# A change to a kernel

A Trainium2 kernel in raw Bass. Each change is traced through the code before it is run; then its result is given, and at the end why.

## The inputs

From the reference program:

~~~python
D_MODEL = 1024
BATCH = 1
SEQ = 512
DEPTH = 2
CHUNK = 64
SUB = 8
EPS = 1e-6
D_FF = 4 * D_MODEL
HALF_MIX = D_MODEL // 2
HG_DK = 128
HG_HEADS = HALF_MIX // 128
HG_DV = HALF_MIX // HG_HEADS
HG_KD = HG_HEADS * HG_DK
HG_VD = HG_HEADS * HG_DV
GLA_HEADS = HALF_MIX // 128
GLA_DV = HALF_MIX // GLA_HEADS
GLA_DK = GLA_DV // 2
GLA_KD = GLA_HEADS * GLA_DK
GLA_VD = GLA_HEADS * GLA_DV
GLA_GATE_RANK = 16
GLA_GATE_TEMP = 16.0
EVEN_SPLITS = (HG_KD, HG_KD, HG_VD, HG_VD, GLA_KD, GLA_KD, GLA_VD, GLA_VD, GLA_GATE_RANK)
EVEN_IN = 2 * HG_KD + 2 * HG_VD + 2 * GLA_KD + 2 * GLA_VD + GLA_GATE_RANK
EVEN_MIX = HG_VD + GLA_VD
MLA_HEADS = D_MODEL // 128
MLA_Q_RANK = 3 * D_MODEL // 8
MLA_KV_RANK = D_MODEL // 4
MLA_NOPE = 128
MLA_ROPE = 64
MLA_V = 128
ODD_SPLITS = (MLA_Q_RANK, MLA_KV_RANK, MLA_ROPE)
ODD_IN = MLA_Q_RANK + MLA_KV_RANK + MLA_ROPE
ROPE_THETA = 10000.0
Q_BLOCK = 128
MAX_POS_OFFSET = 8192
N_EVEN = (DEPTH + 1) // 2
N_ODD = DEPTH // 2
def setup_inputs(seed: int = 0) -> dict:
    key = jax.random.key(seed)
    ks = jax.random.split(key, 18)
    f32 = jnp.float32
    def dense(k, shape):
        return jax.random.normal(k, shape, f32) * shape[-2] ** -0.5
    def gain(k, shape):
        return 1.0 + 0.02 * jax.random.normal(k, shape, f32)
    x = jax.random.normal(ks[0], (BATCH, SEQ, D_MODEL), f32)
    offset = jax.random.randint(ks[1], (BATCH, 1), 0, MAX_POS_OFFSET, dtype=jnp.int32)
    positions = offset + jnp.arange(SEQ, dtype=jnp.int32)[None, :]
    return {
        'x': x,
        'positions': positions,
        'norm_gains': gain(ks[2], (DEPTH, 4, D_MODEL)),
        'ev_w_in': dense(ks[3], (N_EVEN, D_MODEL, EVEN_IN)),
        'hg_lb_table': 0.5 * jax.random.normal(ks[4], (N_EVEN + 1, HG_KD), f32),
        'gla_w_gate': dense(ks[5], (N_EVEN, GLA_GATE_RANK, GLA_KD)),
        'gla_b_gate': 0.1 * jax.random.normal(ks[6], (N_EVEN, GLA_KD), f32),
        'hg_out_norm': gain(ks[7], (N_EVEN, HG_DV)),
        'gla_out_norm': gain(ks[8], (N_EVEN, GLA_DV)),
        'ev_w_out': dense(ks[9], (N_EVEN, EVEN_MIX, D_MODEL)),
        'od_w_in': dense(ks[10], (N_ODD, D_MODEL, ODD_IN)),
        'mla_q_norm': gain(ks[11], (N_ODD, MLA_Q_RANK)),
        'mla_w_uq': dense(ks[12], (N_ODD, MLA_Q_RANK, MLA_HEADS * (MLA_NOPE + MLA_ROPE))),
        'mla_kv_norm': gain(ks[13], (N_ODD, MLA_KV_RANK)),
        'mla_w_ukv': dense(ks[14], (N_ODD, MLA_KV_RANK, MLA_HEADS * (MLA_NOPE + MLA_V))),
        'od_w_out': dense(ks[15], (N_ODD, MLA_HEADS * MLA_V, D_MODEL)),
        'mlp_w1': dense(ks[16], (DEPTH, D_MODEL, D_FF)),
        'mlp_w2': dense(ks[17], (DEPTH, D_FF, D_MODEL)),
    }
def setup_inputs(seed=0):
    import zlib
    import numpy as np
    out = dict(_drawn_inputs(seed))
    spreads = {}
    factors = {'hg_out_norm': 5.228, 'gla_out_norm': 5.345, 'mla_q_norm': 8.0, 'mla_kv_norm': 4.675}
    for name, (base, spread) in spreads.items():
        noise = np.random.default_rng([zlib.crc32(name.encode()), seed]).standard_normal(out[name].shape)
        drawn = base * np.exp(spread * noise) if base else spread * noise
        out[name] = __import__('jax').numpy.asarray(drawn.astype(out[name].dtype))
    for name, factor in factors.items():
        out[name] = (out[name] * factor).astype(out[name].dtype)
    return out
~~~

## The kernel

This version passes the check below. Parts that the changes do not touch are left out, as marked.

~~~python
from contextlib import ExitStack
import concourse.bass as bass
from concourse import mybir
ALU = mybir.AluOpType
ACT = mybir.ActivationFunctionType
F32 = mybir.dt.float32
F32R = mybir.dt.float32r
I32 = mybir.dt.int32
AX_X = mybir.AxisListType.X
P = 128
T = 512
D = 1024
KD = D // P
# ... lines 14 to 16 left out
EPS = 1e-6
EXP_MAX = -87.0
HEADS = 4
GLA_DK = 64
GATE_RANK = 16
# ... lines 22 to 24 left out
Q_RANK_T, KV_RANK_T = 3, 2
MLA_HEADS = 8
NOPE, ROPE, VDIM = 128, 64, 128
SCALE = float(NOPE + ROPE) ** -0.5
MASKED = -1e30
HQ, HF, HI, HG, GQ, GK, GV, GR, GA = 0, 512, 1024, 1536, 2048, 2304, 2560, 3072, 3584
V_LB, V_BG, V_HGN, V_GLN, V_QN, V_KVN, V_ROWS = 64, 72, 74, 75, 76, 79, 81
STAGE, SPLIT = 2, 4
# ... lines 33 to 35 left out
PI_IN = 3.1415925
def trunk(nc, x, positions, norm_gains, ev_w_in, hg_lb_table, gla_w_gate, gla_b_gate, hg_out_norm,
          gla_out_norm, ev_w_out, od_w_in, mla_q_norm, mla_w_uq, mla_kv_norm, mla_w_ukv, od_w_out,
          mlp_w1, mlp_w2, rope_const, out):
    PACKS = [("gla", 0), ("gla", 1), ("hg", 0), ("hg", 1), ("hg", 2), ("hg", 3)]
    HEAD = [4, 5, 6, 7, 0, 1, 2, 3]
    PACK_OF = [0, 0, 1, 1, 2, 3, 4, 5]
    FIRST = [0, 2, 4, 5, 6, 7]
# ... lines 44 to 56 left out
    for st in range(8):
# ... lines 58 to 61 left out
        first = (keys or gates)[:1]
# ... lines 63 to 93 left out
    tile_no = {}
    unit_no = {}
    def add_tile(name, unit=None):
        tile_no[name] = len(tile_no)
# ... lines 98 to 100 left out
        unit_no[name] = len(units)
# ... lines 102 to 107 left out
    add_tile(("ga", 0), add_unit(("ga", 0), [((KD, GATE_RANK), 0, GATE_RANK, rows(w, GA, GA + GATE_RANK))]))
# ... lines 109 to 122 left out
    LATENTS = [3, 4, 0, 1, 2]
    for m in LATENTS:
        add_tile(("oi", m), add_unit(("oi", m), [((KD, P), 0, P, rows(w, m * P, (m + 1) * P))]))
    R0, RH = 5 * P, ROPE // 2
    add_tile(("oi", 5), add_unit(("oi", 5), [((KD, P), c, c + ROPE, rows(w, R0, R0 + ROPE)) for c in (0, ROPE)]))
    add_tile(("oi", 6), add_unit(("oi", 6), [((KD, P), c + d, c + d + RH, rows(w, R0 + RH - d, R0 + 2 * RH - d))
                                             for c in (0, ROPE) for d in (0, RH)]))
    w = mla_w_ukv[0].rearrange("(k p) (h c) -> k p h c", p=P, c=NOPE + VDIM)
    for what, c0 in (("mv", NOPE), ("mk", 0)):
# ... lines 132 to 163 left out
    with ExitStack() as ctx:
        def sb(name, shape, dt=F32, scope=ctx):
            return scope.enter_context(nc.sbuf_tensor(name, shape, dt))
        def sem(name):
            return ctx.enter_context(nc.semaphore(name))
        xT = sb("xT", [P, KD, T])
        h_hi = sb("h_hi", [P, KD, T], F32R)
        h_lo = sb("h_lo", [P, KD, T], F32R)
        a_hi = sb("a_hi", [P, KD, T], F32R)
        a_lo = sb("a_lo", [P, KD, T], F32R)
# ... lines 174 to 186 left out
        tmp = sb("tmp", [P, 2, T])
        rinv = sb("rinv", [P, 2, T])
# ... lines 189 to 207 left out
        with ExitStack() as s3:
            v_tok = sb("v_tok", [P, NT, D], F32, s3)
            kr = sb("kr", [P, T], F32, s3)
            cosd = sb("cosd", [P, T], F32, s3)
            sind = sb("sind", [P, T], F32, s3)
# ... lines 213 to 227 left out
        ms_in, eps_in, r_in = prob[:, 2, :], prob[:, 0, :], prob[:, 1, :]
        bank = [ctx.enter_context(nc.psum_tensor(f"bank{b}", [P, T], F32)) for b in range(2)]
        pp = [ctx.enter_context(nc.psum_tensor(f"pp{b}", [P, 8, P], F32)) for b in range(2)]
        po = ctx.enter_context(nc.psum_tensor("po", [P, T], F32))
        misc = ctx.enter_context(nc.psum_tensor("misc", [P, T], F32))
        s_bank = [pp[0][:, 0:4, :], pp[0][:, 4:8, :], pp[1][:, 0:4, :]]
        s_bank = [v.rearrange("p a b -> p (a b)") for v in s_bank]
# ... lines 235 to 239 left out
        hi_ready, lo_ready = sem("hi_ready"), sem("lo_ready")
        tile_done = sem("tile_done")
# ... lines 242 to 244 left out
        sum_done = [sem(f"sum_done{j}") for j in range(8)]
        ms_ready, y_scaled, x_new, sq_x = sem("ms_ready"), sem("y_scaled"), sem("x_new"), sem("sq_x")
        sq_ready = [sem(f"sq_ready{j}") for j in range(9)]
        sq_used = [sem(f"sq_used{j}") for j in range(9)]
        r_ready = [sem(f"r_ready{j}") for j in range(9)]
        h_f32, h_high, h_ready = sem("h_f32"), sem("h_high"), sem("h_ready")
# ... lines 251 to 259 left out
        sin_arg, sin_ready, qn_ready, qr_ready = sem("sin_arg"), sem("sin_ready"), sem("qn_ready"), sem("qr_ready")
# ... lines 261 to 298 left out
        def wait_bank(eng, n, i=None):
            if i is None:
                if n >= 2:
                    wait_read(eng, n - 2)
            else:
                s, value = read[n - 2]
                eng.wait_ge(s, value + KD * (i - 1))
# ... lines 306 to 326 left out
            def link(self, ins, i=0, per=0):
                self.n += 1
                ins.then_inc(self.sem, 1)
                self.eng.wait_ge(self.sem, self.n + per * i)
# ... lines 331 to 337 left out
        def _(sp):
# ... lines 339 to 345 left out
            def load(u):
                stage_free(u)
                for shape, c0, c1, src in units[u]:
                    size = shape[0] * shape[1]
                    slot = stage[:, u % STAGE, 0:size].rearrange("p (k c) -> p k c", k=shape[0])
# ... lines 351 to 382 left out
        def _(pool):
# ... lines 384 to 419 left out
            def add_squares(j):
                for m in range(1, KD - 1):
                    pool.wait_ge(sq_ready[j], m + 1)
                    if m >= 2:
                        pool.wait_ge(sq_used[j], m - 1)
                    nc.gpsimd.tensor_tensor(acc, acc, square, ALU.add).then_inc(sq_used[j], 1)
            def residual(step):
                if step == 0:
                    pool.wait_ge(x2_ready, KD)
                for k in range(KD):
                    pool.wait_ge(y_scaled, step * KD + k + 1)
                    nc.gpsimd.tensor_tensor(xT[:, k, :], xT[:, k, :], y[:, k, :], ALU.add).then_inc(x_new, 1)
            def square_residual(step):
                pool.wait_ge(x_new, (step + 1) * KD)
                for k in range(KD):
                    ch.link(nc.gpsimd.tensor_tensor(square if k else acc, xT[:, k, :], xT[:, k, :], ALU.mult))
                    if k:
                        ins = nc.gpsimd.tensor_tensor(acc, acc, square, ALU.add)
                        if k < KD - 1:
                            ch.link(ins)
                ins.then_inc(sq_x, 1)
# ... lines 441 to 461 left out
        def _(act):
# ... lines 463 to 473 left out
            def inv_rms(src, width, slot, ready):
                ch.link(nc.scalar.activation(rinv[:, slot, :], src, ACT.Ln, bias=eps[:, 0:1], scale=1.0 / width))
                nc.scalar.activation(rinv[:, slot, :], rinv[:, slot, :], ACT.Exp, scale=-0.5).then_inc(ready, 1)
            def pre_norm(j, xs, hs, split_first=False):
                for k in range(KD):
                    act.wait_ge(x_ready, xs + k + 1)
                    if k >= 2:
                        act.wait_ge(sq_used[j], k - 1)
# ... lines 482 to 484 left out
                act.wait_ge(sq_used[j], KD)
                inv_rms(misc[:, :], D, 0, r_ready[j])
# ... lines 487 to 489 left out
                for k in range(KD):
                    act.wait_ge(h_f32, hs + k + 1)
                    nc.scalar.copy(h_hi[:, k, :], tmp[:, k % 2, :]).then_inc(h_high, 1)
                if split_first:
                    split_high(act, 3)
            def y_square(j, ys, m):
                act.wait_ge(y_ready[j], ys + m + 1)
                if m == 0 and j >= 3:
                    act.wait_ge(sum_done[j - 1], 1)
                if m >= 2:
                    act.wait_ge(sq_used[j], m - 1)
                nc.scalar.activation(acc if m == 0 else square, y[:, m, :], ACT.Square).then_inc(sq_ready[j], 1)
            def post_norm(j):
                if j in (1, 5):
# ... lines 504 to 510 stand in the diff
                for k in range(KD):
                    act.wait_ge(x_new, step * KD + k + 1)
                    nc.scalar.activation(h_hi[:, k, :], xT[:, k, :], ACT.Copy, scale=gain(layer, which, k)).then_inc(h_high, 1)
            def pump(u, i=0):
                split_high(act, u + AHEAD_HI, i)
            nc.scalar.preload_act_table_set("natural_log_exp_and_others")
            act.wait_ge(consts_ready, 4)
            act.wait_ge(vec_ready, 2)
            nc.scalar.activation(lbt[:, 1:3, :], lbt[:, 1:3, :], ACT.Exp).then_inc(vec_ready, 1)
            pre_norm(0, 0, 0, split_first=True)
            n = tile_no[("ga", 0)]
            wait_tile(act, n)
            nc.scalar.copy(ga_t[:, :], bank[n % 2][0:GATE_RANK, :]).then_inc(ga_ready, 1)
            pump(unit_no[("ga", 0)])
            def decay(p, lv):
# ... lines 526 to 530 left out
                if lv < LEVELS:
                    v = halves(d, 64 >> lv)
                    nc.scalar.activation(v[:, :, 0, :], v[:, :, 0, :], ACT.Exp, scale=-s).then_inc(e_ready, 1)
                    nc.scalar.activation(v[:, :, 1, :], v[:, :, 1, :], ACT.Exp, scale=s).then_inc(e_ready, 1)
                elif lv == LEVELS:
                    nc.scalar.activation(d, d, ACT.Exp, scale=-s).then_inc(e_ready, 1)
                    if p >= 2:
                        act.wait_ge(state_ready, p - 1)
                    last = b_sb[:, :].rearrange("p (c j) -> p c j", j=P)[:, :, P - 1]
                    nc.scalar.activation(e_last[:, p % 2, :], last, ACT.Exp, scale=s).then_inc(e_ready, 1)
                else:
                    act.wait_ge(xl_ready, item - 2)
                    nc.scalar.activation(d, b_sb[:, :], ACT.Exp, scale=s).then_inc(e_ready, 1)
            def sigmoid(t, clamped, ready):
# ... lines 545 to 547 left out
                nc.scalar.activation(t, t, ACT.Exp, scale=-1.0).then_inc(ready, 1)
            def evacuate(what, i):
# ... lines 550 to 558 left out
                elif what == "q":
                    scale = 1.0 if PACKS[i][0] == "hg" else GLA_DK ** -0.5
                    nc.scalar.activation(qs[i % 3], ps, ACT.Copy, scale=scale).then_inc(q_ready, 1)
                    if PACKS[i][0] == "hg":
                        act.wait_ge(f_gate, i + 1)
                        nc.scalar.activation(t_f[:, :], t_f[:, :], ACT.Ln).then_inc(f_log, 1)
# ... lines 565 to 572 left out
                elif what == "z":
# ... lines 574 to 580 left out
                    nc.scalar.activation(t_g[:, :], t_g[:, :], ACT.Ln, bias=1.0).then_inc(f_log, 1)
            def head_square(o):
# ... lines 583 to 586 left out
                nc.scalar.activation(sq[:, 0, :], po[:, :], ACT.Square).then_inc(o_sq, 1)
                nc.scalar.activation(sq[:, 1, :], po[:, :], ACT.Copy).then_inc(o_read, 1)
# ... lines 589 to 593 left out
            def head_high(o):
                act.wait_ge(mix_f32, o + 1)
                nc.scalar.copy(a_hi[:, HEAD[o], :], sq[:, 1, :]).then_inc(mix_high, 1)
# ... lines 597 to 615 left out
            def linear_out(name, j):
                for m in range(KD):
                    if m >= 1:
                        y_square(j, 0, m - 1)
                    wait_tile(act, tile_no[(name, m)])
# ... lines 621 to 625 left out
            def mlp(layer, j):
                n0, u0 = tile_no[("mlp", layer, 0, 0)], unit_no[("mlp", layer, 0, 0)]
                def group(i, last):
                    for m in range(2 * KD):
                        n = n0 + m
                        wait_tile(act, n, i)
                        if m < KD:
                            if m >= 2:
                                act.wait_ge(hid_f32[layer], m - 1 + KD * i)
                            nc.scalar.activation(sq[:, m % 2, :], bank[n % 2][:, :], ACT.Relu).then_inc(relu_ready[layer], 1)
                        if not last or m < 2 * KD - AHEAD_HI or layer == 0:
                            pump(u0 + m, i)
                        if m < KD:
                            act.wait_ge(hid_f32[layer], m + 1 + KD * i)
                            nc.scalar.copy(a_hi[:, m, :], tmp[:, m % 2, :]).then_inc(hid_high[layer], 1)
                        elif last and m > KD:
# ... lines 642 to 647 left out
            mlp(0, 3)
            scaled_high(1, 1, 0, 2 * KD)
            for i, m in enumerate(LATENTS):
                n = tile_no[("oi", m)]
                wait_tile(act, n)
                nc.scalar.activation(y[:, m, :], bank[n % 2][:, :], ACT.Copy).then_inc(c_ready, 1)
                act.wait_ge(c_ready, i + 1)
                if i >= 2:
# ... lines 656 to 675 stand in the diff
                        n = tile_no[(what, g, j)]
                        wait_tile(act, n)
                        dst = v_tok[:, j, g * T:(g + 1) * T] if what == "mv" else y[:, 4 * g + j, :]
                        nc.scalar.activation(dst, bank[n % 2][:, :], ACT.Copy).then_inc(
                            vt_ready if what == "mv" else kt_ready, 1)
                    pump(unit_no[(what, g)])
            def q_evacuate(a):
                if a == 1:
                    act.wait_ge(rope_ready, 1)
                for hh in range(2):
                    n = tile_no[("qn", a, hh)]
                    wait_tile(act, n)
                    nc.scalar.activation(qn[:, a % 2, hh, :], bank[n % 2][:, :], ACT.Copy,
                                         scale=SCALE).then_inc(qn_ready, 1)
                pump(unit_no[("qn", a)])
                wait_tile(act, tile_no[("qr", a, 1)])
                pump(unit_no[("qr", a)])
            def att_out(h):
                act.wait_ge(pv_done, h + 1)
                nc.scalar.copy(a_hi[:, h, :], po[:, :]).then_inc(att_high, 1)
            q_evacuate(0)
            for j in range(4 * MLA_HEADS + 2):
                if j % 8 == 0 and j // 8 + 1 < MLA_HEADS // 2:
                    q_evacuate(j // 8 + 1)
                if j < 4 * MLA_HEADS:
                    width = (j % 4 + 1) * P
                    act.wait_ge(nmax_ready, j + 1)
                    nc.scalar.activation(prob[:, j % 3, 0:width], s_bank[j % 3][:, 0:width], ACT.Exp,
# ... lines 704 to 710 left out
            for m in range(2 * NT):
                n = tile_no[("out", m)]
                wait_tile(act, n)
                nc.scalar.activation(y[:, m, :], bank[n % 2][:, :], ACT.Copy).then_inc(out_ready, 1)
        @block.vector
        def _(dve):
# ... lines 717 to 719 left out
            def pre_norm(j, layer, which, hs):
                dve.wait_ge(r_ready[j], 1)
                for k in range(KD + 1):
                    if 2 <= k < KD:
                        dve.wait_ge(h_ready, hs + k - 1)
                    if k < KD:
                        nc.vector.scalar_tensor_tensor(out=tmp[:, k % 2, :], in0=xT[:, k, :], scalar=gain(layer, which, k),
                                                       in1=rinv[:, 0, :], op0=ALU.mult, op1=ALU.mult).then_inc(h_f32, 1)
                    if k >= 1:
                        dve.wait_ge(h_high, hs + k)
                        nc.vector.tensor_tensor(h_lo[:, k - 1, :], tmp[:, (k - 1) % 2, :],
                                                h_hi[:, k - 1, :].bitcast(F32), ALU.subtract).then_inc(h_ready, 1)
                dve.wait_ge(h_ready, hs + KD)
            def scale_output(j, layer, which, after, hs):
                dve.wait_ge(r_ready[j], 1)
                for k in range(KD + 2):
                    if k < KD:
                        nc.vector.scalar_tensor_tensor(out=y[:, k, :], in0=y[:, k, :], scalar=gain(layer, which, k),
                                                       in1=rinv[:, 1, :], op0=ALU.mult, op1=ALU.mult).then_inc(y_scaled, 1)
                    if k >= 2 and after is not None:
                        dve.wait_ge(h_high, hs + k - 1)
                        nc.vector.scalar_tensor_tensor(out=h_lo[:, k - 2, :], in0=xT[:, k - 2, :],
                                                       scalar=gain(*after, k - 2), in1=h_hi[:, k - 2, :].bitcast(F32),
                                                       op0=ALU.mult, op1=ALU.subtract).then_inc(h_ready, 1)
# ... lines 744 to 757 left out
            for k in range(KD):
                n = tile_no[("x", k)]
                wait_tile(dve, n)
                nc.vector.tensor_copy(xT[:, k, :], bank[n % 2][:, :]).then_inc(x_ready, 1)
# ... lines 762 to 765 left out
            wait_tile(dve, tile_no[("ga", 0)])
# ... lines 767 to 817 left out
            def cumulate(p):
                dve.wait_ge(f_log, p + 1)
                dve.wait_ge(f_gate, p + 1)
                for c in range(NT):
                    s = slice(c * P, (c + 1) * P)
                    ins = nc.vector.tensor_tensor_scan(b_sb[:, s], ones[:, :], t_f[:, s], 0.0, ALU.mult, ALU.add)
                ins.then_inc(b_ready, 1)
            def head_gate(o):
# ... lines 826 to 830 left out
                nc.vector.tensor_tensor(sq[:, 1, :], sq[:, 1, :], y[:, o % GATE_SLOTS, :], ALU.mult).then_inc(mix_f32, 1)
# ... lines 832 to 835 left out
            def update_state(p):
# ... lines 837 to 839 left out
                for cc in range(1, NT - 1):
                    ins = nc.vector.scalar_tensor_tensor(
# ... lines 842 to 845 left out
                ins.then_inc(state_ready, 1)
            def group(o, c):
# ... lines 848 to 852 left out
                nc.vector.tensor_tensor(pm, pp[idx % 2][:, 0:PAIRS, :].rearrange("p l t -> p (l t)"),
                                        masks[:, :, :].rearrange("p l t -> p (l t)"), ALU.mult).then_inc(p_read, 1)
                dve.wait_ge(p_read, idx + 1)
                nc.vector.tensor_reduce(a_sb[:, idx % 4, :], pm.rearrange("p (l t) -> p t l", l=PAIRS),
                                        AX_X, ALU.add).then_inc(a_ready, 1)
                if c == 2 and FIRST[PACK_OF[o]] == o:
                    update_state(PACK_OF[o])
            for i, (tile, col, items, groups, end) in enumerate(SLOTS):
                if tile is not None:
                    if tile[0] in "fg":
                        clamp(*tile)
                    if col is not None:
                        wait_tile(dve, tile_no[tile])
# ... lines 866 to 877 left out
            def linear_out(name, j):
                for m in range(KD):
                    n = tile_no[(name, m)]
                    wait_tile(dve, n)
                    nc.vector.tensor_copy(y[:, m, :], bank[n % 2][:, :]).then_inc(y_ready[j], 1)
                    pump(unit_no[(name, m)])
                    for k in ([m - 1] if m >= 1 else []) + ([m] if m == KD - 1 else []):
                        if name == "eo":
                            n = tile_no[("x2", k)]
                            wait_tile(dve, n)
                            nc.vector.tensor_copy(xT[:, k, :], bank[n % 2][:, :]).then_inc(x2_ready, 1)
            def mlp(layer, j):
                n0, u0 = tile_no[("mlp", layer, 0, 0)], unit_no[("mlp", layer, 0, 0)]
                dve.wait_ge(y_zero[layer], 1)
                def group(i, last):
                    for m in range(2 * KD):
                        n = n0 + m
                        if m < KD:
                            dve.wait_ge(relu_ready[layer], m + 1 + KD * i)
                            if m >= 2:
                                dve.wait_ge(hid_ready[layer], m - 1 + KD * i)
                            nc.vector.tensor_tensor(tmp[:, m % 2, :], sq[:, m % 2, :], bank[n % 2][:, :],
                                                    ALU.mult).then_inc(hid_f32[layer], 1)
                        else:
                            wait_tile(dve, n, i)
                            nc.vector.tensor_tensor(y[:, m - KD, :], y[:, m - KD, :], bank[n % 2][:, :],
                                                    ALU.add).then_inc(y_ready[j], 1)
                        if not last or m < 2 * KD - AHEAD_LO or layer == 0:
                            pump(u0 + m, i)
                        if m < KD:
                            dve.wait_ge(hid_high[layer], m + 1 + KD * i)
                            nc.vector.tensor_tensor(a_lo[:, m, :], tmp[:, m % 2, :], a_hi[:, m, :].bitcast(F32),
# ... lines 910 to 916 stand in the diff
                ch.link(nc.vector.scalar_tensor_tensor(out=rinv[:, 0, :], in0=rinv[:, 0, :], scalar=EPS,
                                                       in1=rinv[:, 0, :], op0=ALU.mult, op1=ALU.mult))
                group(GROUPS - 1, True)
                dve.wait_ge(sum_done[j], 1)
                nc.vector.scalar_tensor_tensor(out=rinv[:, 1, :], in0=misc[:, :], scalar=1.0 / D, in1=rinv[:, 0, :],
                                               op0=ALU.mult, op1=ALU.add).then_inc(ms_ready, 1)
            linear_out("eo", 1)
# ... lines 924 to 928 left out
            ch.link(nc.vector.tensor_scalar(ang[:, :], ang[:, :], ropec[:, 0:1], None, ALU.mult))
            for dst, turn in ((sind, 0.0), (cosd, 0.25)):
                n_, r_ = tmp[:, 0, :], dst[:, :]
                ch.link(nc.vector.tensor_scalar(n_, ang[:, :], 0.15915494309189535, turn, ALU.mult, ALU.add))
                ch.link(nc.vector.tensor_scalar(n_, n_, MAGIC, None, ALU.add))
                ch.link(nc.vector.tensor_scalar(n_, n_, MAGIC, None, ALU.subtract))
                ch.link(nc.vector.scalar_tensor_tensor(out=r_, in0=n_, scalar=-TWO_PI_A, in1=ang[:, :],
                                                       op0=ALU.mult, op1=ALU.add))
                ch.link(nc.vector.scalar_tensor_tensor(out=r_, in0=n_, scalar=-TWO_PI_B, in1=r_,
                                                       op0=ALU.mult, op1=ALU.add))
                ch.link(nc.vector.scalar_tensor_tensor(out=r_, in0=n_, scalar=-TWO_PI_C, in1=r_,
                                                       op0=ALU.mult, op1=ALU.add))
                ch.link(nc.vector.tensor_scalar(r_, r_, turn * 6.283185307179586, None, ALU.add))
                ins = nc.vector.tensor_scalar(r_, r_, PI_IN, -PI_IN, ALU.min, ALU.max)
                if turn == 0.0:
                    ch.link(ins)
            ins.then_inc(sin_arg, 1)
# ... lines 946 to 963 stand in the diff
            def rotate(n_plain, n_swapped, scale, dst, ready, done):
                wait_tile(dve, n_plain)
                nc.vector.scalar_tensor_tensor(out=dst, in0=bank[n_plain % 2][:, :], scalar=scale, in1=cosd[:, :],
                                               op0=ALU.mult, op1=ALU.mult).then_inc(rot_read, 1)
                wait_tile(dve, n_swapped)
                if done:
                    dve.wait_ge(ready, done)
                nc.vector.scalar_tensor_tensor(out=ang[:, :], in0=bank[n_swapped % 2][:, :], scalar=scale, in1=sind[:, :],
# ... lines 972 to 991 stand in the diff
            ch.link(nc.vector.tensor_tensor(ang[:, :], qn[:, 1, 1, :], sind[:, :], ALU.mult))
            ch.link(nc.vector.tensor_tensor(kr[:, :], kr[:, :], ang[:, :], ALU.add))
            dve.wait_ge(r_ready[4], 1)
            nc.vector.tensor_tensor(kr[:, :], kr[:, :], ms_in, ALU.mult).then_inc(rope_ready, 1)
            for what in ("mv", "mk"):
                for g in range(2):
                    wait_tile(dve, tile_no[(what, g, 3)])
                    pump(unit_no[(what, g)])
            def q_evacuate(a):
                wait_tile(dve, tile_no[("qn", a, 1)])
                pump(unit_no[("qn", a)])
                rotate(tile_no[("qr", a, 0)], tile_no[("qr", a, 1)], SCALE, qr[:, a % 2, :], qr_ready, a)
                pump(unit_no[("qr", a)])
            def att_out(h):
                dve.wait_ge(att_high, h + 1)
                nc.vector.tensor_tensor(a_lo[:, h, :], po[:, :], a_hi[:, h, :].bitcast(F32),
# ... lines 1008 to 1010 left out
            for j in range(4 * MLA_HEADS + 2):
                if j % 8 == 0 and j // 8 + 1 < MLA_HEADS // 2:
                    q_evacuate(j // 8 + 1)
                if j < 4 * MLA_HEADS:
                    width = (j % 4 + 1) * P
                    dve.wait_ge(s_done, j + 1)
                    nc.vector.tensor_reduce(stat[:, 0, j:j + 1], s_bank[j % 3][:, 0:width], AX_X, ALU.max,
                                            negate=True).then_inc(nmax_ready, 1)
                if 1 <= j <= 4 * MLA_HEADS:
                    i = j - 1
                    width = (i % 4 + 1) * P
                    dve.wait_ge(prob_exp, i + 1)
                    ch.link(nc.vector.reciprocal(stat[:, 2, i:i + 1], stat[:, 1, i:i + 1]))
                    nc.vector.tensor_scalar(prob[:, i % 3, 0:width], prob[:, i % 3, 0:width], stat[:, 2, i:i + 1], None,
                                            ALU.mult).then_inc(prob_ready, 1)
# ... lines 1026 to 1039 left out
        def _(pe):
            def mm3(dst, wh, wl, xh, xl_, first, last):
                nc.tensor.matmul(dst, wh, xl_, start=first, stop=False)
                nc.tensor.matmul(dst, wl, xh, start=False, stop=False)
                return nc.tensor.matmul(dst, wh, xh, start=False, stop=last)
            def slot(u, cols):
                n = unit_size(u)
                return (w_hi[:, u % SPLIT, 0:n].rearrange("p (k c) -> p k c", c=cols),
                        w_lo[:, u % SPLIT, 0:n].rearrange("p (k c) -> p k c", c=cols))
            def feature_tile(u, n, src_hi, src_lo, ready=None, base=0, i=None, kt=KD, k0=0, cols=P, c0=0, width=P, order=None):
                wh, wl = slot(u, cols)
                pe.wait_ge(lo_ready, u + 1 + (0 if i is None else 16 * (i - 1)))
                wait_bank(pe, n, i)
                for j, k in enumerate(order or range(kt)):
                    if ready is not None:
                        pe.wait_ge(ready, base + j + 1)
                    c = slice(c0, c0 + width)
# ... lines 1057 to 1062 stand in the diff
                                 stop=(k == total - 1 if last is None else last)).then_inc(sq_used[j], 1)
            def norm_sums(j):
                for k in range(KD):
                    sum_squares(j, k)
            def output_sum(j):
                pe.wait_ge(sq_used[j], KD - 2)
                nc.tensor.matmul(misc[:, :], ones[:, :], acc, start=True, stop=False)
                pe.wait_ge(sq_ready[j], KD)
                nc.tensor.matmul(misc[:, :], ones[:, :], square, start=False, stop=True).then_inc(sum_done[j], 1)
            def residual_sum(j):
                pe.wait_ge(sq_x, j // 2)
                nc.tensor.matmul(s_bank[0], ones[:, :], acc, start=True, stop=True).then_inc(sum_done[j], 1)
            pe.wait_ge(consts_ready, 4)
            pe.wait_ge(vec_in, 16 * 9)
            nc.tensor.transpose(misc[:, 0:V_ROWS], vrows[:, :], ident[0:V_ROWS, 0:V_ROWS]).then_inc(vec_done, 1)
            for k in range(KD):
                n = tile_no[("x", k)]
                pe.wait_ge(x_in[k // 2], 16)
                wait_bank(pe, n)
                for t in range(NT):
                    ins = nc.tensor.transpose(bank[n % 2][:, t * P:(t + 1) * P], x_tok[:, t, k * P:(k + 1) * P], ident[:, :])
# ... lines 1084 to 1091 stand in the diff
                if what == "z":
                    pe.wait_ge(ga_ready, 1)
                    wait_bank(pe, n)
                    nc.tensor.matmul(bank[n % 2][:, :], w_gate[:, i * P:(i + 1) * P], ga_t[:, :], start=True,
                                     stop=True).then_inc(tile_done, 1)
                    return
                if what == "w":
                    pe.wait_ge(v_raw, i + 1)
                    wait_bank(pe, n)
                    for t in range(NT):
                        ins = nc.tensor.transpose(bank[n % 2][:, t * P:(t + 1) * P],
                                                  vbuf[:, i % 4, t * P:(t + 1) * P], ident[:, :])
                    ins.then_inc(tile_done, 1)
                    return
                feature_tile(unit_no[tile], n, h_hi, h_lo)
            def head_rows(o):
                w_ = P if HEAD[o] < 4 else GLA_DK
                first = (o - FIRST[PACK_OF[o]]) * w_
                return slice(first, first + w_)
# ... lines 1111 to 1127 left out
            def outputs(o, c):
# ... lines 1129 to 1134 left out
                ins = nc.tensor.matmul(po[:, s], vbuf[:, o % 4, s], a_sb[:, idx % 4, :], start=True, stop=(c == 0))
                if c >= 1:
                    pe.wait_ge(state_ready, p + 1)
                    ins = nc.tensor.matmul(po[:, s], state[r, c - 1, :], qes[p % 2][r, s], start=False, stop=True)
                if c == NT - 1:
                    ins.then_inc(o_done, 1)
# ... lines 1141 to 1146 left out
            def transpose_keys(p):
# ... lines 1148 to 1151 left out
                for c in range(NT - 1):
                    ins = nc.tensor.transpose(misc[:, c * P:(c + 1) * P], ke[:, c * P:(c + 1) * P], ident[:, :])
                ins.then_inc(ket_done, 1)
            def chunk_states(p):
                heads = [o for o in range(8) if PACK_OF[o] == p]
                pe.wait_ge(ket_ready, p + 1)
                pe.wait_ge(v_ready, heads[-1] + 1)
                pe.wait_ge(*misc_read[-1])
                misc_read.append((state_ready, p + 1))
                for c in range(NT - 1):
                    s = slice(c * P, (c + 1) * P)
                    for o in heads:
                        r = head_rows(o)
# ... lines 1165 to 1171 stand in the diff
                for o in SUMS[i]:
                    head_sum(o)
                for o, c in groups:
                    first = FIRST[PACK_OF[o]] == o
                    if c == 0 and first:
                        transpose_keys(PACK_OF[o])
                    pairs(o, c)
                    if c == 2 and first:
                        chunk_states(PACK_OF[o])
            def linear_out(name, j, ready):
                for m in range(KD):
                    feature_tile(unit_no[(name, m)], tile_no[(name, m)], a_hi, a_lo, ready if m == 0 else None,
                                 order=HEAD if name == "eo" else None)
                    for k in ([m - 1] if m >= 1 else []) + ([m] if m == KD - 1 else []):
                        if name == "eo":
                            n = tile_no[("x2", k)]
                            pe.wait_ge(x_again, 16)
                            wait_bank(pe, n)
                            for t in range(NT):
                                ins = nc.tensor.transpose(bank[n % 2][:, t * P:(t + 1) * P],
                                                          x_tok[:, t, k * P:(k + 1) * P], ident[:, :])
                            ins.then_inc(tile_done, 1)
                output_sum(j)
            def mlp(layer, j, hs):
# ... lines 1196 to 1203 stand in the diff
                group(0)
                with pe.Fori(1, GROUPS - 1) as i:
                    group(1, i)
                residual_sum(j - 1)
                group(GROUPS - 1)
                output_sum(j)
# ... lines 1210 to 1223 stand in the diff
                wh, wl = slot(u, T)
                pe.wait_ge(lo_ready, u + 1)
                for t in range(NT):
                    n = tile_no[("mv", g, t)]
                    s = slice(t * P, (t + 1) * P)
                    wait_bank(pe, n)
                    for k in range(KV_RANK_T):
                        pe.wait_ge(h_ready, 3 * KD + k + 1)
                        ins = mm3(bank[n % 2][:, :], h_hi[:, 3 + k, s], h_lo[:, 3 + k, s], wh[:, k, :], wl[:, k, :],
                                  k == 0, k == KV_RANK_T - 1)
                    ins.then_inc(tile_done, 1)
            for g in range(2):
                for j in range(4):
                    feature_tile(unit_no[("mk", g)], tile_no[("mk", g, j)], h_hi, h_lo, kt=KV_RANK_T, k0=3, cols=T, c0=j * P)
            def project_q(a):
                for what in ("qn", "qr"):
                    for hh in range(2):
                        feature_tile(unit_no[(what, a)], tile_no[(what, a, hh)], h_hi, h_lo,
                                     h_ready if a == 0 else None, 3 * KD + 2, kt=Q_RANK_T, cols=2 * P, c0=hh * P)
            def scores(j):
                h, qb = divmod(j, 4)
                a, hh = divmod(h, 2)
                s = slice(qb * P, (qb + 1) * P)
                r = slice(hh * ROPE, (hh + 1) * ROPE)
                width = (qb + 1) * P
                dst = s_bank[j % 3]
                if j >= 3:
                    pe.wait_ge(prob_exp, j - 2)
                if qb == 0 and hh == 0:
                    pe.wait_ge(qr_ready, a + 1)
                    wait_read(pe, tile_no[("qn", a, 1)])
                nc.tensor.matmul(dst[:, 0:width], qr[r, a % 2, s], kr[r, 0:width], start=True, stop=False)
                nc.tensor.matmul(dst[:, 0:width], qn[:, a % 2, hh, s], y[:, h, 0:width], start=False, stop=False)
                nc.tensor.matmul(dst[:, width - P:width], mask_q[:, :], mask_k[:, :], start=False,
                                 stop=True).then_inc(s_done, 1)
            def transposes(j):
# ... lines 1260 to 1262 left out
                for kb in range(j % 4 + 1):
                    ins = nc.tensor.transpose(t_bank[j % 2][:, kb, :], prob[:, j % 3, kb * P:(kb + 1) * P], ident[:, :])
                ins.then_inc(pt_done, 1)
            def values(h):
                pe.wait_ge(pt_ready, 4 * h + 4)
                if h >= 1:
                    pe.wait_ge(att_ready, h)
                for kb in range(NT):
                    ins = nc.tensor.matmul(po[:, kb * P:T], v_tok[:, kb, h * P:(h + 1) * P], p_t[:, kb, kb * P:T],
                                           start=(kb == 0), stop=(kb == NT - 1))
                ins.then_inc(pv_done, 1)
            project_q(0)
# ... lines 1275 to 1281 stand in the diff
                if j < 4 * MLA_HEADS:
                    scores(j)
                if j >= 6 and j % 4 == 2:
                    values(j // 4 - 1)
                if 2 <= j:
                    transposes(j - 2)
            values(MLA_HEADS - 1)
            linear_out("oo", 5, att_ready)
            mlp(1, 7, 3 * KD + 5)
            for m in range(2 * NT):
                half, t = divmod(m, NT)
                n = tile_no[("out", m)]
                pe.wait_ge(x_new, 3 * KD + 4 * (half + 1))
                wait_bank(pe, n)
                for k in range(4):
                    ins = nc.tensor.transpose(bank[n % 2][:, k * P:(k + 1) * P],
                                              xT[:, 4 * half + k, t * P:(t + 1) * P], ident[:, :])
                ins.then_inc(tile_done, 1)
# ... lines 1300 to 1317 left out
~~~

## The check

Each version is built for the chip and then run in the instruction-level simulator with its race detector on. The run must end, and the outputs must be finite and agree with the reference within bounds. A version can fail by a data race, a semaphore race, a deadlock, NaN or inf, wrong values, a read of memory that it has not written, or a refusal by the build. The simulator fills memory that was never written with NaN and refuses most reads of bytes that still belong to an earlier tile.

## Change 1, to the kernel above

~~~diff
--- before.py
+++ after.py
@@ -504,7 +504,7 @@
                     act.wait_ge(sum_done[j], 1)
                     inv_rms(misc[:, :], D, 1, r_ready[j])
                 else:
-                    act.wait_ge(ms_ready, {3: 2, 7: 5}[j])
+                    act.wait_ge(ms_ready, {3: 2, 7: 6}[j])
                     ch.link(nc.scalar.activation(rinv[:, 1, :], rinv[:, 1, :], ACT.Ln))
                     nc.scalar.activation(rinv[:, 1, :], rinv[:, 1, :], ACT.Exp, scale=-0.5).then_inc(r_ready[j], 1)
             def scaled_high(step, layer, which, hs):
@@ -656,20 +656,29 @@
                     act.wait_ge(sq_used[8], i - 1)
                 nc.scalar.activation(sq[:, i % 2, :], y[:, m, :], ACT.Square).then_inc(sq_ready[8], 1)
                 pump(unit_no[("oi", m)])
+                if i == 1:
+                    act.wait_ge(sin_arg, 1)
+                    nc.scalar.activation(sind[:, :], sind[:, :], ACT.Sin).then_inc(sin_ready, 1)
+                    nc.scalar.activation(cosd[:, :], cosd[:, :], ACT.Sin).then_inc(sin_ready, 1)
+                    nc.scalar.preload_act_table_set("natural_log_exp_and_others")
+            def inv_root(v, ready):
+                ch.link(nc.scalar.activation(v, v, ACT.Ln))
+                nc.scalar.activation(v, v, ACT.Exp, scale=-0.5).then_inc(ready, 1)
+            def latent_high(i):
+                act.wait_ge(h_f32, KD + i + 1)
+                nc.scalar.copy(h_hi[:, LATENTS[i], :], tmp[:, i % 2, :]).then_inc(h_high, 1)
+            act.wait_ge(ms_ready, 3)
+            inv_root(rinv[:, 1, :], r_ready[8])
+            latent_high(0)
+            latent_high(1)
             for m in (5, 6):
                 wait_tile(act, tile_no[("oi", m)])
                 pump(unit_no[("oi", m)])
-            act.wait_ge(ms_ready, 3)
-            for v, ready in ((rinv[:, 1, :], r_ready[8]), (rinv[:, 0, :], r_ready[8]), (ms_in, r_ready[4])):
-                ch.link(nc.scalar.activation(v, v, ACT.Ln))
-                nc.scalar.activation(v, v, ACT.Exp, scale=-0.5).then_inc(ready, 1)
-            for j, k in enumerate(LATENTS):
-                act.wait_ge(h_f32, KD + j + 1)
-                nc.scalar.copy(h_hi[:, k, :], tmp[:, j % 2, :]).then_inc(h_high, 1)
-            act.wait_ge(sin_arg, 1)
-            nc.scalar.activation(sind[:, :], sind[:, :], ACT.Sin).then_inc(sin_ready, 1)
-            nc.scalar.activation(cosd[:, :], cosd[:, :], ACT.Sin).then_inc(sin_ready, 1)
-            nc.scalar.preload_act_table_set("natural_log_exp_and_others")
+            act.wait_ge(ms_ready, 4)
+            inv_root(rinv[:, 0, :], r_ready[8])
+            for i in range(2, 5):
+                latent_high(i)
+            inv_root(ms_in, r_ready[4])
             for what in ("mv", "mk"):
                 for g in range(2):
                     for j in range(4):
@@ -910,7 +919,7 @@
                                                     ALU.subtract).then_inc(hid_ready[layer], 1)
                 with dve.Fori(0, GROUPS - 1) as i:
                     group(i, False)
-                j_in, count = j - 1, 0 if layer == 0 else 3
+                j_in, count = j - 1, 0 if layer == 0 else 4
                 dve.wait_ge(sum_done[j_in], 1)
                 nc.vector.tensor_scalar(rinv[:, 0, :], s_bank[0], 1.0 / D, EPS, ALU.mult, ALU.add).then_inc(ms_ready, 1)
                 dve.wait_ge(ms_ready, count + 1)
@@ -946,18 +955,17 @@
             for m in LATENTS:
                 wait_tile(dve, tile_no[("oi", m)])
                 pump(unit_no[("oi", m)])
-            def latents():
-                order = ((3, V_KVN, 1), (4, V_KVN + 1, 1), (0, V_QN, 0), (1, V_QN + 1, 0), (2, V_QN + 2, 0))
-                for j in range(6):
-                    if 2 <= j < 5:
-                        dve.wait_ge(h_ready, 3 * KD + j - 1)
-                    if j < 5:
-                        k, g, slot = order[j]
-                        dve.wait_ge(r_ready[8], 1 if slot == 1 else 2)
+            def latents(first, last):
+                for j in range(first, last + 1):
+                    if j < last:
+                        if j >= 2:
+                            dve.wait_ge(h_ready, 3 * KD + j - 1)
+                        k = LATENTS[j]
+                        g, slot = (V_KVN + j, 1) if j < 2 else (V_QN + j - 2, 0)
                         nc.vector.scalar_tensor_tensor(out=tmp[:, j % 2, :], in0=y[:, k, :], scalar=vec[:, g:g + 1],
                                                        in1=rinv[:, slot, :], op0=ALU.mult, op1=ALU.mult).then_inc(h_f32, 1)
-                    if j >= 1:
-                        k = order[j - 1][0]
+                    if j > first:
+                        k = LATENTS[j - 1]
                         dve.wait_ge(h_high, 3 * KD + j)
                         nc.vector.tensor_tensor(h_lo[:, k, :], tmp[:, (j - 1) % 2, :], h_hi[:, k, :].bitcast(F32),
                                                 ALU.subtract).then_inc(h_ready, 1)
@@ -972,20 +980,24 @@
                                                op0=ALU.mult, op1=ALU.mult).then_inc(rot_read, 1)
                 wait_read(dve, n_swapped)
                 nc.vector.tensor_tensor(dst, dst, ang[:, :], ALU.add).then_inc(ready, 1)
+            dve.wait_ge(sum_done[4], 1)
+            ch.link(nc.vector.tensor_scalar(ms_in, s_bank[0], 1.0 / D, EPS, ALU.mult, ALU.add))
+            ch.link(nc.vector.tensor_scalar(eps_in, ms_in, EPS, None, ALU.mult))
+            dve.wait_ge(sq_used[8], 2)
+            nc.vector.scalar_tensor_tensor(out=rinv[:, 1, :], in0=po[:, :], scalar=1.0 / (KV_RANK_T * P),
+                                           in1=eps_in, op0=ALU.mult, op1=ALU.add).then_inc(ms_ready, 1)
+            dve.wait_ge(r_ready[8], 1)
+            latents(0, 2)
             for m in (5, 6):
                 n = tile_no[("oi", m)]
                 wait_tile(dve, n)
                 nc.vector.tensor_copy(qn[:, 1, m - 5, :], bank[n % 2][:, :]).then_inc(kr_read, 1)
                 pump(unit_no[("oi", m)])
-            dve.wait_ge(sum_done[4], 1)
-            ch.link(nc.vector.tensor_scalar(ms_in, s_bank[0], 1.0 / D, EPS, ALU.mult, ALU.add))
-            ch.link(nc.vector.tensor_scalar(eps_in, ms_in, EPS, None, ALU.mult))
             dve.wait_ge(sq_used[8], 5)
-            ch.link(nc.vector.scalar_tensor_tensor(out=rinv[:, 1, :], in0=po[:, :], scalar=1.0 / (KV_RANK_T * P),
-                                                   in1=eps_in, op0=ALU.mult, op1=ALU.add))
             nc.vector.scalar_tensor_tensor(out=rinv[:, 0, :], in0=misc[:, :], scalar=1.0 / (Q_RANK_T * P), in1=eps_in,
                                            op0=ALU.mult, op1=ALU.add).then_inc(ms_ready, 1)
-            latents()
+            dve.wait_ge(r_ready[8], 2)
+            latents(2, 5)
             dve.wait_ge(sin_ready, 2)
             ch.link(nc.vector.tensor_scalar(sind[:, :], sind[:, :], ropec[:, 1:2], None, ALU.mult))
             ch.link(nc.vector.tensor_tensor(kr[:, :], qn[:, 1, 0, :], cosd[:, :], ALU.mult))
@@ -1057,6 +1069,18 @@
                     ins = mm3(bank[n % 2][0:width, :], wh[:, k, c], wl[:, k, c], src_hi[:, k0 + k, :],
                               src_lo[:, k0 + k, :], j == 0, j == kt - 1)
                 ins.then_inc(tile_done, 1)
+            def tile_pair(u, n, hs, cols=(P, P)):
+                for d in range(2):
+                    pe.wait_ge(lo_ready, u + d + 1)
+                    wait_bank(pe, n + d)
+                for k in range(KD):
+                    pe.wait_ge(h_ready, hs + k + 1)
+                    for d in range(2):
+                        wh, wl = slot(u + d, cols[d])
+                        ins = mm3(bank[(n + d) % 2][0:cols[d], :], wh[:, k, :], wl[:, k, :], h_hi[:, k, :], h_lo[:, k, :],
+                                  k == 0, k == KD - 1)
+                        if k == KD - 1:
+                            ins.then_inc(tile_done, 1)
             def sum_squares(j, k, total=KD, dst=misc, first=None, last=None):
                 pe.wait_ge(sq_ready[j], k + 1)
                 nc.tensor.matmul(dst[:, :], ones[:, :], sq[:, k % 2, :], start=(k == 0 if first is None else first),
@@ -1084,8 +1108,7 @@
                 ins.then_inc(tile_done, 1)
             pe.wait_ge(vec_ready, 1)
             norm_sums(0)
-            n, u = tile_no[("ga", 0)], unit_no[("ga", 0)]
-            feature_tile(u, n, h_hi, h_lo, h_ready, 0, cols=GATE_RANK, width=GATE_RANK)
+            tile_pair(unit_no[("ga", 0)], tile_no[("ga", 0)], 0, (GATE_RANK, P))
             def project(tile, col):
                 n = tile_no[tile]
                 what, i = tile
@@ -1165,7 +1188,7 @@
                         ins = nc.tensor.matmul(misc[r, s], ke_t[:, c, r], vbuf[:, o % 4, s], start=True, stop=True)
                 ins.then_inc(kv_done, 1)
             for i, (tile, col, items, groups, end) in enumerate(SLOTS):
-                if tile is not None:
+                if tile is not None and i > 0:
                     project(tile, col)
                 for o, c in OUTPUTS[i]:
                     outputs(o, c)
@@ -1196,8 +1219,10 @@
                 n0, u0 = tile_no[("mlp", layer, 0, 0)], unit_no[("mlp", layer, 0, 0)]
                 def group(g, i=None):
                     n, u = n0 + 2 * KD * g, u0 + 2 * KD * g
-                    for m in range(KD):
-                        feature_tile(u + m, n + m, h_hi, h_lo, h_ready if g == 0 and m == 0 else None, hs, i)
+                    if g == 0:
+                        tile_pair(u, n, hs)
+                    for m in range(2 if g == 0 else 0, KD):
+                        feature_tile(u + m, n + m, h_hi, h_lo, i=i)
                     for m in range(KD, 2 * KD):
                         ready = hid_ready[layer] if m == KD else None
                         feature_tile(u + m, n + m, a_hi, a_lo, ready, KD * (g if i is None else i), i)
@@ -1210,14 +1235,17 @@
             linear_out("eo", 1, mix_ready)
             mlp(0, 3, KD)
             for i, m in enumerate(LATENTS + [5, 6]):
-                feature_tile(unit_no[("oi", m)], tile_no[("oi", m)], h_hi, h_lo, h_ready if i == 0 else None, 2 * KD)
+                if i == 0:
+                    tile_pair(unit_no[("oi", m)], tile_no[("oi", m)], 2 * KD)
+                elif i >= 2:
+                    feature_tile(unit_no[("oi", m)], tile_no[("oi", m)], h_hi, h_lo)
                 if 1 <= i <= 2:
                     if i == 1:
                         pe.wait_ge(r_ready[3], 1)
                     sum_squares(8, i - 1, dst=po, first=i == 1, last=i == 2)
                 elif 3 <= i <= 5:
                     sum_squares(8, i - 1, first=i == 3, last=i == 5)
-                if i == 5:
+                if i == 4:
                     residual_sum(4)
             for g in range(2):
                 u = unit_no[("mv", g)]
@@ -1275,7 +1303,7 @@
             pe.wait_ge(consts_ready, 6)
             pe.wait_ge(rope_ready, 1)
             pe.wait_ge(r_ready[8], 2)
-            pe.wait_ge(ms_ready, 3)
+            pe.wait_ge(ms_ready, 4)
             for j in range(4 * MLA_HEADS + 2):
                 if j % 8 == 0 and j // 8 + 1 < MLA_HEADS // 2:
                     project_q(j // 8 + 1)
~~~

### Trace

1. The diff, hunk by hunk.
- `post_norm`: the ms_ready threshold for j=7 goes from 5 to 6.
- ACT latents: the two Sin calls on `sind`/`cosd` move to i==1. `inv_root` and `latent_high` are new. h_hi rows for latents 0 and 1 are copied before the waits on tiles ("oi",5) and ("oi",6), the other three after. Touches rinv, ms_in, tmp, h_hi, ms_ready, r_ready[8], r_ready[4], h_high.
- DVE `mlp`: count for layer 1 goes from 3 to 4.
- DVE `latents(first, last)`: split in two parts; touches tmp, h_lo, h_f32, h_high, h_ready.
- DVE body: sum_done[4], ms_in, eps_in, rinv[:,1] and `latents(0, 2)` now precede the evacuation of oi 5 and 6; rinv[:,0] and `latents(2, 5)` follow it.
- PE: new `tile_pair`, used for ga plus the first slot, for the first two tiles of mlp group 0, and for the first two oi tiles. SLOTS[0] no longer calls `project`.
- PE: `residual_sum(4)` moves from i==5 to i==4. The wait before attention becomes ms_ready 4.

2. ms_ready counts. Layer 0's `mlp` gives 1 and 2, so post_norm(3) waits 2. The new rinv[:,1] instruction gives 3 and rinv[:,0] gives 4. Layer 1 uses count=4: its first increment gives 5, `dve.wait_ge(ms_ready, count + 1)` waits 5, and the last gives 6, which `{3: 2, 7: 6}` matches. PE's wait of 4 also agrees. All printed increments come from DVE in its queue. The numbers close.

3. Early Sin. ACT at i==1 waits `sin_arg` 1. DVE increments it before its LATENTS loop, and the printed range-reduction code there waits only on its own chain; lines 924 to 928 are left out. The sind result is linked before the cosd pass, so one increment covers both. PE at i=2 needs tile i=0 read, which ACT has done by then. The Ln/Exp set is preloaded again after Sin, before `inv_root`. No printed cycle appears.

4. `tile_pair` banks. n and n+1 fall in different banks, and `wait_bank(pe, n + d)` is issued for both before the first matmul. The two accumulation groups are interleaved, and the Trainium skill says a `first_mm` matmul clears only its own 2 KiB bank on the quadrants it writes, so neither group clears the other's bits. `tile_done` is incremented d=0 then d=1 at k=7, matching tile order.
Could `lo_ready` at u+2 hang? It needs the DVE split to run at least two units ahead. AHEAD_LO is in left-out lines, so this stays undecided. `split_high(act, 3)` before the pump of ga suggests that the high split runs well ahead.
Whether SLOTS[0] has tile ga+1 and unit ga+1 also rests on left-out lines.

5. Can the sums deadlock? DVE waits `sum_done[4]` after all five latent tiles. PE at i=4 runs the fifth tile, then `sum_squares(8, 3)`, needing sq_ready[8] at 4. ACT at i=3 supplies that after sq_used[8] reaches 2 (PE at i=2). Then comes `residual_sum(4)`, waiting sq_x 2 from Pool. So sum_done[4] is reached without DVE's or ACT's later work.
DVE's wait `sq_used[8], 2` is met at PE i=2, so po is complete before it is read. s_bank[0] was last read for ms_ready 1, and PE passed `r_ready[3]` at i==1, which lies behind that. This closes.

6. The moved h_hi write. ACT now runs `latent_high(0)`: `act.wait_ge(h_f32, KD + i + 1)`, then `nc.scalar.copy(h_hi[:, LATENTS[i], :], tmp[:, i % 2, :])`. With LATENTS = [3, 4, 0, 1, 2] it writes h_hi[:, 3, :], and `latent_high(1)` writes h_hi[:, 4, :].
Who still reads those rows? On PE, i=5 and i=6 are tiles ("oi",5) and ("oi",6), through `feature_tile(unit_no[("oi", m)], tile_no[("oi", m)], h_hi, h_lo)`. Defaults kt=KD and k0=0 make k run 0 to 7, so both tiles read h_hi[:, 3, :] and h_hi[:, 4, :], and h_lo likewise. They need the old normalised input there.

7. Is there a wait that puts the write after those reads? Following ACT backwards: h_f32 KD+1 comes from DVE `latents(0, 2)`, behind `r_ready[8]` 1. That follows ACT's `inv_root`, behind ms_ready 3. ms_ready 3 follows DVE's waits `sum_done[4]` 1 and `sq_used[8]` 2. On PE, sq_used[8]=2 comes at i=2 and sum_done[4] at i=4, both before the matmuls of i=5 and i=6. The DVE LATENTS loop waits only tiles 3, 4, 0, 1, 2.
The waits on tiles 5 and 6 exist on both engines, but now stand after the early part: `for m in (5, 6): wait_tile(act, ...)` follows `latent_high(1)`, and DVE's follows `latents(0, 2)`. Before the change both preceded every latent write.

8. Could PE be held back or ahead by something else? After i=4, PE's i=5 tile needs lo_ready and the bank read of tile i=3, neither tied to h_high. Tile 6 waits for the i=4 tile's evacuation. Nothing in either direction relates these reads to the write. The same holds for DVE's `nc.vector.tensor_tensor(h_lo[:, k, :], ...)` with k = 3 and 4, gated only by h_high 3*KD+1 and +2. Two rows of each buffer are thus written by ACT and DVE while PE may still be reading them.

9. Other places, briefly. h_ready still gains five, so hs = 3*KD+5 for layer 1 holds. `latents(2, 5)` waits 3*KD+1 and up before reusing tmp. ms_in is rooted by ACT after ms_ready 4, behind the eps_in read. PE's mv reads wait h_ready 3*KD+k+1 and follow oi 6 on PE.

10. Weighing. The h_hi and h_lo overwrite against PE's reads for oi 5 and 6 is unordered on every run, whatever the timing. Wrong rope keys could follow, but the race detector should report the unordered accesses first. The AHEAD_LO doubt is weaker and rests on unseen lines. The forecast is a data race on h_hi rows 3 and 4, with h_lo alongside.

Verdict before the run: it fails with a data race (chance of passing: 4 in 100).

### Result

The version failed with a data race.

~~~text
RaceCondition: Single-core race (core 0)
WRITE(h_hi) without proper synchronization with prior op READ(h_hi) which is PE instruction #3092, but this WRITE is only synchronized with PE instructions through #3055.
Prior Instruction I-7680 :  PE Matmult out=[dt.float32@bank1_set:[[512, 128], [1, 512]]] in=[dt.float32r@h_hi_set+1536:[[4096, 128], [1, 512]], dt.float32r@w_hi_set+3456:[[4096, 128], [1, 128]]] start_tensor_calc=False stop_tensor_calc=False tile_size=(128, 128) tile_position=(0, 0) 
Current Instruction I-2003 : ACT TensorCopy wait:S[h_f32]>=9 out=[dt.float32r@h_hi_set+1536:[[4096, 128], [1, 512]]] in=[dt.float32@tmp_set:[[1024, 128], [1, 512]]]  update:S[h_high]++1
~~~

## Trying a fix

Steps 6 to 8 found this. The racing WRITE is ACT's `latent_high(0)`, waiting `h_f32` 9; offset 1536 is row 3 of `h_hi`. The prior READ is PE #3092; synchronization reaches #3055. Rows 3 and 4 of `h_hi` and `h_lo` need tile ("oi", 6) first, on both engines.

~~~diff
--- before.py
+++ after.py
@@ -670,9 +670,9 @@
             act.wait_ge(ms_ready, 3)
             inv_root(rinv[:, 1, :], r_ready[8])
-            latent_high(0)
-            latent_high(1)
             for m in (5, 6):
                 wait_tile(act, tile_no[("oi", m)])
                 pump(unit_no[("oi", m)])
+            latent_high(0)
+            latent_high(1)
             act.wait_ge(ms_ready, 4)
             inv_root(rinv[:, 0, :], r_ready[8])
@@ -987,6 +987,4 @@
             nc.vector.scalar_tensor_tensor(out=rinv[:, 1, :], in0=po[:, :], scalar=1.0 / (KV_RANK_T * P),
                                            in1=eps_in, op0=ALU.mult, op1=ALU.add).then_inc(ms_ready, 1)
-            dve.wait_ge(r_ready[8], 1)
-            latents(0, 2)
             for m in (5, 6):
                 n = tile_no[("oi", m)]
@@ -994,4 +992,6 @@
                 nc.vector.tensor_copy(qn[:, 1, m - 5, :], bank[n % 2][:, :]).then_inc(kr_read, 1)
                 pump(unit_no[("oi", m)])
+            dve.wait_ge(r_ready[8], 1)
+            latents(0, 2)
             dve.wait_ge(sq_used[8], 5)
             nc.vector.scalar_tensor_tensor(out=rinv[:, 0, :], in0=misc[:, :], scalar=1.0 / (Q_RANK_T * P), in1=eps_in,
~~~

ACT and DVE both wait for tile ("oi", 6) before writing rows 3 and 4, so PE's last reads of the old input come first. All counts stay. The early root, the early Sin, the split latents and `tile_pair` remain. PE reaches tiles 5 and 6 without any latent write, so no cycle appears. The remaining risk is a fault after this point, hidden so far, in left-out lines; `tile_pair` for the first two oi tiles has already run. Chance of passing: 88 in 100.

The patched version passed the check.

The run confirms that putting both engines' latent writes behind tile ("oi", 6) removes the fault; the patched version was not run on a chip. The patch cures it, but gives up the writing of latents 0 and 1 before tiles 5 and 6 are done. DVE's first products into `tmp` now wait too, which the fault did not ask for. The run did not test the ACT and DVE hunks apart.

## Why change 1 failed

The deciding rule comes from code and message: a write must be ordered, by a wait or a chain of waits, after every earlier read of the same rows by another engine. Before the change, ACT and DVE each ran `wait_tile` for tiles ("oi", 5) and ("oi", 6) ahead of every latent write. The fault is not the simulator's alone: the Trainium skill's overview calls unsynced concurrent access to the same memory a real hazard.

The trace in hindsight. Steps 6 and 7 decided it, and their ordering argument holds. A side remark in step 6 is false: it calls the old contents of those rows normalised, but `scaled_high` and `scale_output` leave the residual times the gain there, and `kr` takes the inverse root only later, from `ms_in`. The ordering argument does not rest on it.

The `h_lo` race of steps 8 and 10 follows from the same code but is not named by the message; the patched version puts those writes behind tile 6 as well. Step 4 rested on left-out lines for AHEAD_LO and SLOTS[0]. The patched version keeps `tile_pair` and the early Sin, so in the simulator neither hangs.

To carry over. When a change moves an in-place overwrite of a matmul operand ahead of waits on later tiles, list every later PE tile that still reads those rows, default k ranges included, and find the wait that covers the last one.
